# A change to a kernel

A Trainium2 kernel in raw Bass. Each change is traced through the code before it is run; then its result is given, and at the end why.

## The inputs

From the reference program:

~~~python
D_MODEL = 1024
BATCH = 1
SEQ = 512
DEPTH = 1
EPS = 1e-6
ROPE_THETA = 500000.0
ROT_FRAC = 4
GLA_HEADS = 4
GLA_DK = 64
GLA_DV = 128
GLA_GATE_RANK = 16
GLA_TAU = 16.0
GLA_CHUNK = 64
DSA_HEADS = 8
DSA_HD = 64
IDX_HEADS = 8
IDX_DIM = 64
DSA_TOPK_MAX = 256
Q_BLOCK = 128
N_GROUPS = 4
EXPERTS_PER_GROUP = 8
N_EXPERTS = N_GROUPS * EXPERTS_PER_GROUP
EXPERT_TOPK = 2
D_EXPERT = D_MODEL // 4
N_BRANCHES = 2
N_MOD = 6
GLA_QK = GLA_HEADS * GLA_DK
GLA_V = GLA_HEADS * GLA_DV
DSA_W = DSA_HEADS * DSA_HD
IDX_Q = IDX_HEADS * IDX_DIM
SPLIT_SIZES = (GLA_QK, GLA_QK, GLA_V, GLA_V, GLA_GATE_RANK,
               DSA_W, DSA_W, DSA_W, IDX_Q, IDX_DIM, IDX_HEADS,
               N_BRANCHES * D_MODEL)
D_IN = sum(SPLIT_SIZES)
kernel_name = "hybrid_gla_dsa_hmoe_block"
_drawn_inputs = setup_inputs
def setup_inputs(seed: int = 0) -> dict:
    key = jax.random.key(seed)
    ks = jax.random.split(key, 32)
    D = D_MODEL
    def nrm(k, shape, scale):
        return jax.random.normal(k, shape, jnp.float32) * scale
    def gain(k, n):
        return 1.0 + 0.02 * jax.random.normal(k, (DEPTH, n), jnp.float32)
    return {
        "x": nrm(ks[0], (BATCH, SEQ, D), 1.0),
        "c": nrm(ks[1], (BATCH, D), 1.0),
        "positions": jnp.broadcast_to(jnp.arange(SEQ, dtype=jnp.int32), (BATCH, SEQ)),
        "w_ada": nrm(ks[2], (DEPTH, D, N_MOD * D), 0.2 * D ** -0.5),
        "b_ada": nrm(ks[3], (DEPTH, N_MOD * D), 0.02),
        "g_pre_mix": gain(ks[4], D),
        "g_post_mix": gain(ks[5], D),
        "g_pre_ffn": gain(ks[6], D),
        "g_post_ffn": gain(ks[7], D),
        "w_in": nrm(ks[8], (DEPTH, D, D_IN), D ** -0.5),
        "w_gla_a2": nrm(ks[9], (DEPTH, GLA_GATE_RANK, GLA_QK), GLA_GATE_RANK ** -0.5),
        "b_gla_a": nrm(ks[10], (DEPTH, GLA_QK), 0.1),
        "g_gla_out": gain(ks[11], GLA_DV),
        "g_idx_k": gain(ks[12], IDX_DIM),
        "w_proj_gla": nrm(ks[13], (DEPTH, GLA_V, D), GLA_V ** -0.5),
        "w_proj_dsa": nrm(ks[14], (DEPTH, DSA_W, D), DSA_W ** -0.5),
        "w_out": nrm(ks[15], (DEPTH, D, D), D ** -0.5),
        "w_router_g": nrm(ks[16], (DEPTH, D, N_GROUPS), D ** -0.5),
        "b_router_g": nrm(ks[17], (DEPTH, N_GROUPS), 0.01),
        "w_router_e": nrm(ks[18], (DEPTH, D, N_EXPERTS), D ** -0.5),
        "b_router_e": nrm(ks[19], (DEPTH, N_EXPERTS), 0.01),
        "w_e_gate": nrm(ks[20], (DEPTH, N_EXPERTS, D, D_EXPERT), D ** -0.5),
        "w_e_up": nrm(ks[21], (DEPTH, N_EXPERTS, D, D_EXPERT), D ** -0.5),
        "w_e_down": nrm(ks[22], (DEPTH, N_EXPERTS, D_EXPERT, D), D_EXPERT ** -0.5),
    }
def setup_inputs(seed=0):
    import zlib
    import numpy as np
    out = dict(_drawn_inputs(seed))
    spreads = {}
    factors = {'g_pre_mix': 4.93,
     'g_post_mix': 8.0,
     'g_pre_ffn': 2.994,
     'g_post_ffn': 8.0,
     'b_gla_a': 5.221,
     'g_gla_out': 7.908,
     'g_idx_k': 6.909,
     'b_router_g': 5.991,
     'b_router_e': 5.545}
    for name, (base, spread) in spreads.items():
        noise = np.random.default_rng([zlib.crc32(name.encode()), seed]).standard_normal(out[name].shape)
        drawn = base * np.exp(spread * noise) if base else spread * noise
        out[name] = __import__('jax').numpy.asarray(drawn.astype(out[name].dtype))
    for name, factor in factors.items():
        out[name] = (out[name] * factor).astype(out[name].dtype)
    return out
~~~

## The kernel

This version passes the check below. Parts that the changes do not touch are left out, as marked.

~~~python
from contextlib import ExitStack
import numpy as np
import concourse.bass as bass
from concourse import mybir
ALU = mybir.AluOpType
ACT = mybir.ActivationFunctionType
F32 = mybir.dt.float32
F32R = mybir.dt.float32r
BF16 = mybir.dt.bfloat16
I32 = mybir.dt.int32
U32 = mybir.dt.uint32
AX = mybir.AxisListType
P = 128
D = 1024
SEQ = 512
TT = SEQ // P
# ... lines 17 to 61 left out
def layer(nc, x, c, positions, w_ada, b_ada, g_pre_mix, g_post_mix, g_pre_ffn, g_post_ffn, w_in,
# ... lines 63 to 77 left out
    with ExitStack() as ctx:
        place = {}
        def sb(name, shape, dt=F32):
            place[name] = (nc.sbuf_base + 31) // 32 * 32
            return ctx.enter_context(nc.sbuf_tensor(name, shape, dt))
        def rounded(name, n):
            return nc.alloc_sbuf_tensor_at(name + "_r", [P, n], F32R, offset=place[name])
        def sem(name):
            return ctx.enter_context(nc.semaphore(name))
        arena = sb("arena", [P, 4 * WELEM])
        yc = arena[:, 4 * 4096:6 * 4096].rearrange("p (t w n) -> p t w n", t=TT, w=2)
# ... lines 89 to 114 left out
        yb = sig_mem[:, 0:2048].rearrange("p (b n) -> p b n", b=2)
# ... lines 116 to 119 left out
        last_hot = sig_mem[:, 3584:4096].rearrange("p (t n) -> p t n", t=TT)
# ... lines 121 to 132 left out
        gfb = gla_mem[:, 2048:3072]
# ... lines 134 to 162 left out
        st = sb("st", [P, 64])
# ... lines 164 to 177 left out
        rt = rtmp_mem[:, 0:64].rearrange("p (a t) -> p a t", t=TT)
# ... lines 179 to 204 left out
        home = {key: ((0, 1), (3, 2))[n % 2] for n, key in enumerate(split_order)}
# ... lines 206 to 210 left out
        split_at = {key: 4 * n for n, key in enumerate(["h"] + split_order[:8] + ["g", "q"] + split_order[8:])}
# ... lines 212 to 251 left out
        names = ["A0", "A1", "S0", "S1", "T0", "T1", "O", "G"]
        ps, bank = {}, {}
        for n in names:
            ps[n] = ctx.enter_context(nc.psum_tensor("ps" + n, [P, 512], F32))
            bank[n] = Bank(sem(n + "_full"), sem(n + "_free"))
        ld_x = [sem(f"ld_x{t}") for t in range(TT)]
        ld_vec, ld_rows, ld_pos = (sem(n) for n in ("ld_vec", "ld_rows", "ld_pos"))
        ld_small, ld_rt = sem("ld_small"), sem("ld_rt")
        ring_in = [sem(f"ring_in{i}") for i in range(4)]
        ring_out = sem("ring_out")
        const_ready = sem("const_ready")
        vT_ready, rowb_ready, c_ready = sem("vT_ready"), sem("rowb_ready"), sem("c_ready")
        ss_ready, rs_ready, xn_ready = sem("ss_ready"), sem("rs_ready"), sem("xn_ready")
        hraw, h_ready = sem("hraw"), sem("h_ready")
        mrow_ready = sem("mrow_ready")
        sin_in, sin_out, rope_ready = sem("sin_in"), sem("sin_out"), sem("rope_ready")
        stage_in, stage_roped = sem("stage_in"), sem("stage_roped")
        ikw_in, ki_ready, wi_ready = sem("ikw_in"), sem("ki_ready"), sem("wi_ready")
        qiT_ready, kiT_ready, qT_ready, kT_ready, val_ready = (sem(n) for n in ("qiT_ready", "kiT_ready", "qT_ready", "kT_ready", "val_ready"))
        gaT_ready, z_in, zexp_ready, b_ready = (sem(n) for n in ("gaT_ready", "z_in", "zexp_ready", "b_ready"))
        relu_ready, relu_used = sem("relu_ready"), sem("relu_used")
        s_masked, p_exp, p_ready = (sem(n) for n in ("s_masked", "p_exp", "p_ready"))
        pT_ready, ob_ready = [sem("pT_ready0"), sem("pT_ready1")], sem("ob_ready")
        gqk_ready, gv_ready, gs_in, gs_ready = (sem(n) for n in ("gqk_ready", "gv_ready", "gs_in", "gs_ready"))
        ex_in, ex_exp, ex_ready = (sem(n) for n in ("ex_in", "ex_exp", "ex_ready"))
        kN_ready, sc_ready, state_ready, oss_ready, oms_ready, osq_ready, oan_ready, oa_ready = (
            sem(n) for n in ("kN_ready", "sc_ready", "state_ready", "oss_ready", "oms_ready", "osq_ready", "oan_ready", "oa_ready"))
        sig_ready, mix_ready = sem("sig_ready"), sem("mix_ready")
        mixT_ready = [sem("mixT_act"), sem("mixT_dve")]
        h2T_ready = [sem("h2T_dve"), sem("h2T_act")]
        h2g_ready = [sem("h2g_dve"), sem("h2g_act")]
        gd_ready = sem("gd_ready")
        ld_xr = [sem("ld_xr0"), sem("ld_xr1")]
        rss_ready, rms_ready, rsq_ready, x1_ready, xss_ready, xms_ready, xsq_ready, xn2_ready = (
            sem(n) for n in ("rss_ready", "rms_ready", "rsq_ready", "x1_ready", "xss_ready", "xms_ready", "xsq_ready", "xn2_ready"))
        xr_ready = sem("xr_ready")
        out_order = [(0, 0), (0, 1), (1, 0), (1, 1), (2, 0), (3, 0), (2, 1), (3, 1)]
        xn2_stored = [sem("xn2_stored0"), sem("xn2_stored1")]
        ge_in, ge_out, em_ready, pos_ready = (sem(n) for n in ("ge_in", "ge_out", "em_ready", "pos_ready"))
        slot_ready, ada_out, spread_rows = sem("slot_ready"), sem("ada_out"), sem("spread_rows")
        ada_in = [sem("ada_in0"), sem("ada_in1"), sem("ada_in2")]
        we_in, wd_in = [sem(f"we_in{z}") for z in range(3)], [sem(f"wd_in{z}") for z in range(3)]
        mod_stored, ld_ffn = sem("mod_stored"), sem("ld_ffn")
        xg_in = [sem("xg_in0"), sem("xg_in1")]
        idx_set, silu_ready, act_ready, actT_ready, yb_ready = (
            sem(n) for n in ("idx_set", "silu_ready", "act_ready", "actT_ready", "yb_ready"))
        y_stored, yb_act = [sem("y_stored0"), sem("y_stored1")], sem("yb_act")
        yc_in = [sem(f"yc_in{t}") for t in range(TT)]
        fw_ready, fss_ready, fms_ready, fsq_ready, fin_ready, out_done = (
            sem(n) for n in ("fw_ready", "fss_ready", "fms_ready", "fsq_ready", "fin_ready", "out_done"))
        dstep, pstep, h2m_ready, xg_clear = (sem(n) for n in ("dstep", "pstep", "h2m_ready", "xg_clear"))
        c32_ready, lnv_ready, lnq_ready = (sem(n) for n in ("c32_ready", "lnv_ready", "lnq_ready"))
        we_last = [sem("we_last0"), sem("we_last1")]
# ... lines 305 to 311 stand in the diff
        items = [("ada", 0, q) for q in range(4)]
        items += [("in", O_IQ), ("in", O_DK), ("in", O_DQ), ("in", O_DV), ("in", O_GQ), ("in", O_GG), ("in", O_GV)]
        items += [("in", O_BG), ("in", O_BG + D), ("proj", 0), ("in", O_BG + 512), ("in", O_BG + D + 512), ("proj", 1)]
        items += [("out", 0), ("out", 1)]
        item_at = {it: n for n, it in enumerate(items)}
        def slot_of(it):
            if it in splits:
                return splits[it][0]
            return area[ada_spot[it[2]] if it[0] == "ada" else 2]
        def ring_wait(eng, it):
            n = item_at[it]
            extra = sum(1 for m, o in enumerate(items[:n + 1]) if m % 4 == n % 4 and o[0] == "proj")
            eng.wait_ge(ring_in[n % 4], 16 * (n // 4 + 1 + extra))
        def filled(eng, turn, name=None):
            name = name or where[turn]
            eng.wait_ge(bank[name].full, bank[name].at[turn] + 1)
            return ps[name], bank[name].free
        @block.tensor
        def _(pe):
            def take(name, turn):
                n = bank[name].turn(turn)
                if n:
                    pe.wait_ge(bank[name].free, n)
                return ps[name]
            flip = {"T": 0, "A": 0}
            def take_next(kind, turn):
                name = f"{kind}{flip[kind] % 2}"
                flip[kind] += 1
                where[turn] = name
                return take(name, turn), bank[name].full
            pe.wait_ge(const_ready, 1)
            pe.wait_ge(ld_vec, 16 * 7)
            t, full = take_next("T", "vec")
            nc.tensor.transpose(t[:, 0:90], vrows[:, :], ident[0:90, 0:90]).then_inc(full, 1)
            pe.wait_ge(const_ready, 2)
            pe.wait_ge(ld_rows, 16 * 4)
            g = take("G", "rows")
            nc.tensor.matmul(g[:, 0:228], ones[0:1, :], rows[:, :], start=True, stop=True).then_inc(bank["G"].full, 1)
            for k in range(KD):
                t, full = take_next("T", ("x", k))
                for tt in range(TT):
                    if k == 0:
                        pe.wait_ge(xn_ready, tt + 1)
                    last = nc.tensor.transpose(t[:, tt * P:(tt + 1) * P], x_in[:, tt, k * P:(k + 1) * P], ident[:, :])
                last.then_inc(full, 1)
            def ada(grp):
                if grp == 0:
                    pe.wait_ge(c32_ready, 1)
                a, full = take_next("A", ("ada", grp))
                for k in range(KD):
                    it = ("ada", grp, k // 2)
                    if k % 2 == 0:
                        ring_wait(pe, it)
# ... lines 365 to 590 left out
            def gate_rows(dg, tag, names):
                for n, name in enumerate(names):
                    g = take(name, (tag, n))
                    nc.tensor.matmul(g[:, :], ones[:, :], dg[:, n * 512:(n + 1) * 512], start=True, stop=True).then_inc(bank[name].full, 1)
            def branches(n, cb):
                split_wait(("proj", n))
                w = parts(("proj", n), KD)
                for b, key in enumerate(("g", "q")):
# ... lines 599 to 619 left out
            def x1_turn(tt):
                for half in range(2):
                    pe.wait_ge(x1_ready, 2 * tt + half + 1)
                    t, full = take_next("T", ("x1", tt, half))
                    for q in range(4):
                        k = 4 * half + q
# ... lines 626 to 643 left out
            def out_first():
                a = [take_next("A", ("out", 0, n)) for n in range(2)]
                for part in range(2):
                    for n in range(2):
                        split_wait(("out", n))
                        w = parts(("out", n), KD)
                        for k in range(4 * part, 4 * part + 4):
# ... lines 651 to 653 left out
                        if part:
# ... lines 655 to 688 left out
            def slots(tt):
                s = take("S1", "slots") if tt == 0 else ps["S1"]
# ... lines 691 to 703 left out
            def first_rows(tt):
                pe.wait_ge(hot_ready, tt + 1)
                for half in range(2):
                    t = take(f"T{half}", "first_rows") if tt == 0 else ps[f"T{half}"]
                    for q in range(4):
                        last = nc.tensor.matmul(t[:, q * P:(q + 1) * P], x1(tt)[:, (4 * half + q) * P:(4 * half + q + 1) * P], first_hot[:, tt, :], start=(tt == 0 and q == 0), stop=(tt == TT - 1 and q == 3))
                    if tt == TT - 1:
                        last.then_inc(bank[f"T{half}"].full, 1)
# ... lines 712 to 739 left out
            def turn_rows(j, b, loads):
                pe.wait_ge(xg_in[b], 16 * (loads + 1))
                for half in range(2):
                    name = f"T{half}"
                    pe.wait_ge(bank[name].free, base[name] + j)
                    for q in range(4):
                        k = 4 * half + q
                        last = nc.tensor.transpose(ps[name][:, q * P:(q + 1) * P], xg[:, b, k * P:(k + 1) * P], ident[:, :])
                    last.then_inc(bank[name].full, 1)
            def gate_up_product(j, b, z, loads, g, g_turn, half_pair=None):
                pe.wait_ge(bank[g].free, base[g] + g_turn)
                pe.wait_ge(we_in[z], 16 * 4 * (loads + 1))
                for k in range(KD):
# ... lines 753 to 755 left out
                    for q, w in enumerate(gu_sets[z]):
                        gu = w.rearrange("p (g k f) -> p g k f", g=2, k=KD)[:, :, k, :]
                        last = nc.tensor.matmul(ps[g][64 * q:64 * q + 64, :].rearrange("p (g f) -> p g f", g=2), h2g[:, b, k, 64 * q:64 * q + 64], gu,
                                                start=(k == 0), stop=(k == KD - 1))
                last.then_inc(bank[g].full, 1)
            def turn_last_hot():
                pe.wait_ge(hot_ready, TT + 1)
                s = take("S1", "last_hot")
                for tt in range(TT):
                    last = nc.tensor.transpose(s[:, tt * P:(tt + 1) * P], last_hot[:, tt, :], ident[:, :])
                last.then_inc(bank["S1"].full, 1)
            def turn_act(j, b):
                pe.wait_ge(act_ready, j + 1)
                pe.wait_ge(bank["O"].free, base["O"] + j)
                for q in range(2):
                    last = nc.tensor.transpose(ps["O"][:, q * P:(q + 1) * P], aact[:, b, q * P:(q + 1) * P], ident[:, :])
                last.then_inc(bank["O"].full, 1)
            def down_product(j, b, z, loads):
                pe.wait_ge(actT_ready, j + 1)
                pe.wait_ge(wd_in[z], 16 * 2 * (loads + 1))
                for n in range(2):
                    name = f"A{n}"
                    pe.wait_ge(bank[name].free, base[name] + j)
                    for kf in range(2):
                        for q in range(2):
                            last = nc.tensor.matmul(ps[name][64 * q:64 * q + 64, :], actT[:, b, kf, 64 * q:64 * q + 64],
                                                    down_sets[z][q][:, D * kf + 512 * n:D * kf + 512 * (n + 1)], start=(kf == 0), stop=(kf == 1))
                    last.then_inc(bank[name].full, 1)
            for j in range(NPAIR):
                gate_up_product(j, j % 2, j % 3, j // 3, MOE_G[j % 2], j // 2, j - (NPAIR - 2) if j >= NPAIR - 2 else None)
                if j == 0:
                    all_ranks()
                if j == 2:
                    more_slots()
                if j == NPAIR - 1:
                    pe.wait_ge(slot_ready, 2)
                    n_ov = pe.value_load(ovi[0:1, NOV:NOV + 1], min_val=0, max_val=NOV // 2)
                if 0 < j <= OWN_DOWN:
                    turn_act(j - 1, (j - 1) % 2)
                if j < NPAIR - 1:
                    turn_rows(j + 1, (j + 1) % 2, j // 2)
                if 0 < j <= OWN_DOWN:
                    down_product(j - 1, (j - 1) % 2, (j - 1) % 3, (j - 1) // 3)
                if j == 4:
                    turn_last_hot()
                if j >= OWN_DOWN:
                    turn_act(j, j % 2)
                    down_product(j, j % 2, j % 3, j // 3)
            with pe.If(n_ov > 0):
                with pe.Fori(0, n_ov) as v:
                    turn_rows(NPAIR + v, 0, NPAIR // 2 - 1 + v)
                    gate_up_product(NPAIR + v, 0, 1, OV_LOADS + v, "G", NPAIR // 2 + v)
                    turn_act(NPAIR + v, 0)
                    down_product(NPAIR + v, 0, 1, OV_LOADS + v)
            def last_part(tt):
                for half, (name, turns) in enumerate(sum_banks[tt]):
                    if name == "S1":
                        take("S1", "sum")
                    else:
# ... lines 815 to 832 stand in the diff
        @block.sync
        def _(sp):
            for tt in range(TT):
                sp.dma_start(x_in[:, tt, :], x_v[:, tt, :]).then_inc(ld_x[tt], 16)
            vecs = (g_pre_mix, g_pre_ffn, g_post_mix, g_post_ffn)
            for n, v in enumerate(vecs):
                sp.dma_start(vrows[8 * n:8 * n + 8, :], v[0].rearrange("(k p) -> k p", p=P)).then_inc(ld_vec, 16)
            sp.dma_start(vrows[32:34, :], b_gla_a[0].rearrange("(k p) -> k p", p=P)).then_inc(ld_vec, 16)
            sp.dma_start(vrows[34:42, :], c[0].rearrange("(k p) -> k p", p=P)).then_inc(ld_vec, 16)
            sp.dma_start(vrows[42:90, :], b_ada[0].rearrange("(k p) -> k p", p=P)).then_inc(ld_vec, 16)
            def load(n):
                it = items[n]
                if n >= 4:
                    sp.wait_ge(ring_out, {4: 1, 5: 2, 6: 3, 18: 15}.get(n, n - 1))
                dst, s = slot_of(it), ring_in[n % 4]
                if it[0] == "ada":
                    grp, q = it[1:]
                    sp.dma_start(dst.rearrange("p (k n) -> p k n", k=2), ada_v[:, 2 * q:2 * q + 2, grp * 2048:(grp + 1) * 2048]).then_inc(s, 16)
                elif it[0] == "in":
                    sp.dma_start(dst.rearrange("p (k n) -> p k n", k=KD), win_v[:, :, it[1]:it[1] + 512]).then_inc(s, 16)
                elif it[0] == "proj":
                    w = dst.rearrange("p (b k n) -> p b k n", b=2, k=4)
                    for b, src in enumerate((pg_v, pd_v)):
                        sp.dma_start(w[:, b, :, :], src[:, :, it[1] * 512:(it[1] + 1) * 512]).then_inc(s, 16)
                else:
                    sp.dma_start(dst.rearrange("p (k n) -> p k n", k=KD), wo_v[:, :, it[1] * 512:(it[1] + 1) * 512]).then_inc(s, 16)
            for n in range(4):
                load(n)
            load(4)
            load(5)
            sp.dma_start(w_small[:, :, 0:RANK], win_v[:, :, O_GA:O_GA + RANK]).then_inc(ld_small, 16)
            sp.dma_start(w_small[:, :, RANK:NS], win_v[:, :, O_IK:O_IK + 72]).then_inc(ld_small, 16)
            sp.dma_start(a2[:, :], w_gla_a2[0]).then_inc(ld_small, 16)
            def ada_load(m):
                if m == 2:
                    sp.wait_ge(h_ready, KD)
                if m >= 3:
                    sp.wait_ge(ada_out, m - 2)
                sp.dma_start(adab[m % 3], ada_v[:, m % KD, (1 + m // KD) * 2048:(2 + m // KD) * 2048]).then_inc(ada_in[m % 3], 16)
            for n in list(range(6, 17)) + [18, 17]:
                if n == 6:
                    for m in range(6):
                        ada_load(m)
                if n == 7:
                    for m in range(6, 2 * KD):
                        ada_load(m)
                load(n)
                if n == 8:
                    sp.dma_start(w_rt[:, :, 0:GROUPS], w_router_g[0].rearrange("(k p) n -> p k n", p=P)).then_inc(ld_rt, 16)
                    sp.dma_start(w_rt[:, :, GROUPS:], w_router_e[0].rearrange("(k p) n -> p k n", p=P)).then_inc(ld_rt, 16)
            def gate_up(z, q, e):
                for n, src in enumerate((weg_v, weu_v)):
                    dst = gu_sets[z][q][:, 2048 * n:2048 * (n + 1)]
                    sp.dma_start(dst, src[bass.ds(e, 1), :, :].rearrange("a p n -> p (a n)")).then_inc(we_in[z], 16)
            def first_gate_up(q):
                for n, src in enumerate((w_e_gate, w_e_up)):
# ... lines 889 to 926 left out
            for j in range(NPAIR - 2, NPAIR):
                z = j % 3
                sp.wait_ge(bank[MOE_G[(j - 3) % 2]].full, moe_base[MOE_G[(j - 3) % 2]] + (j - 3) // 2 + 1)
                for half in range(2):
                    part = slice(1024 * half, 1024 * (half + 1))
                    for q in range(2):
                        for n, src in enumerate((weg_v, weu_v)):
                            sp.dma_start(gu_sets[z][q][:, 2048 * n:2048 * (n + 1)][:, part], src[2 * j + q][:, part]).then_inc(we_last[j - (NPAIR - 2)] if half else we_in[z], 16)
# ... lines 935 to 946 left out
            for tt in range(TT):
                sp.dma_start(yc[:, tt, :, :], y_v[tt]).then_inc(yc_in[tt], 16)
# ... lines 949 to 951 left out
            for half in range(2):
                part = slice(512 * half, 512 * (half + 1))
                sp.wait_ge(fin_ready, TT + half)
                sp.dma_start(out_v[:, TT - 1, part], x1(TT - 1)[:, part]).then_inc(out_done, 16)
            sp.wait_ge(out_done, 16 * (TT + 1))
        @block.gpsimd
        def _(pool):
            def step(ins):
                pstep_n[0] += 1
                ins.then_inc(pstep, 1)
                pool.wait_ge(pstep, pstep_n[0])
# ... lines 963 to 1009 left out
            for n, src in enumerate((g_pre_ffn[0], b_ada[0, 3 * D:4 * D], b_ada[0, 4 * D:5 * D], mod_dram[0], mod_dram[1])):
# ... lines 1011 to 1051 left out
            def scatter(column, b):
                pool.indirect_dma_start(out=y_dram, out_offset=bass.IndirectOffsetOnAxis(ap=column, axis=0), in_=yb[:, b, :], in_offset=None,
# ... lines 1054 to 1082 left out
        def _(act):
            scratch = kv[:, 0:D]
            for tt in range(TT):
                act.wait_ge(ld_x[tt], 16)
                nc.scalar.activation(scratch[:, 0:D], x_in[:, tt, :], ACT.Square, accum_out=st[:, tt:tt + 1]).then_inc(ss_ready, 1)
# ... lines 1088 to 1112 left out
            def split_hi(key, q=None):
                src, _, hi = splits[key]
                part = slice(None) if q is None else slice(1024 * q, 1024 * (q + 1))
                nc.scalar.copy(hi[:, part], src[:, part]).then_inc(hi_ready, 4 if q is None else 1)
# ... lines 1117 to 1209 left out
            def sigmoid(half, ab, tt):
                turn = (("in", O_BG + ab * D + 512 * half), tt)
                if half:
                    act.wait_ge(mix_ready, tt + 1)
                simple(turn, sig[:, ab, tt, :], sig_ready, half * 2 * TT + ab * TT + tt + 1, func=ACT.Sigmoid)
# ... lines 1215 to 1223 left out
            def gla_squares(ch):
                for h in range(GLA_H):
                    o, _ = filled(act, ("o", ch), "GO"[h % 2])
                    r = h // 2
                    nc.scalar.activation(gscr, o[:, r * P:(r + 1) * P], ACT.Square, accum_out=st[:, 16 + h:17 + h]).then_inc(oss_ready, 1)
# ... lines 1229 to 1231 left out
            for u in range(NU + 1):
# ... lines 1233 to 1239 left out
                if u < NU:
                    for hh in range(2):
                        act.wait_ge(s_masked, 2 * u + hh + 1)
                        z = 4 * (u % 2)
                        nc.scalar.activation(prob[:, u % 2, hh, 0:n], prob[:, u % 2, hh, 0:n], ACT.Exp, bias=sm[:, hh, z:z + 1],
                                             scale=-1.0, accum_out=sm[:, hh, z + 2:z + 3]).then_inc(p_exp, 1)
# ... lines 1246 to 1298 left out
            for ab, key in enumerate((("in", O_BG + D + 512), ("proj", 1))):
# ... lines 1300 to 1309 left out
            def out_squares(tt, n):
                a, _ = filled(act, ("out", tt, n))
                nc.scalar.activation(scratch[:, 0:512], a[:, :], ACT.Square, accum_out=st[:, 29:30] if n else st[:, 56 + tt:57 + tt]).then_inc(rss_ready, 1)
# ... lines 1313 to 1316 left out
            def squares(tt):
# ... lines 1318 to 1320 left out
                nc.scalar.activation(scratch[:, 0:D], x1(tt), ACT.Square, accum_out=st[:, 33:34]).then_inc(xss_ready, 1)
                act.wait_ge(xss_ready, tt + 1)
            def turned(tt):
                if tt >= 2:
                    filled(act, ("lg", tt - 2), "G")
                for half in range(2) if tt == TT - 1 else (1,):
                    t, free = filled(act, ("x1", tt, half))
                    nc.scalar.copy(h2T[:, tt % 2, 4 * half:4 * half + 4, :], t[:, :].rearrange("p (k n) -> p k n", k=4)).then_inc(h2T_ready[half], 1)
                    act.wait_ge(h2T_ready[half], tt + 1)
# ... lines 1330 to 1373 left out
            def gate_copy():
                filled(act, "slots", "S1")
                act.wait_ge(hot_ready, TT)
                for n in range(2):
                    g, free = filled(act, ("gf", n), f"A{n}")
                    nc.scalar.copy(gfb[:, n * 512:(n + 1) * 512], g[:, :]).then_inc(free, 1)
            def rows_taken(j, b, scale=scale2, shift=shift2):
                act.wait_ge(bank["T1"].full, moe_base["T1"] + j + 1)
                for q in range(4):
                    shifted(h2g[:, b, 4 + q, :], ps["T1"][:, q * P:(q + 1) * P], 4 + q, h2g_ready[1], scale, shift)
                act.wait_ge(h2g_ready[1], 4 * j + 4)
                act.sem_inc(bank["T1"].free, 1)
            def gate_silu(j, b, g, g_turn):
                act.wait_ge(bank[g].full, moe_base[g] + g_turn + 1)
                nc.scalar.activation(gact[:, b, :], ps[g][:, 0:DE], ACT.Silu).then_inc(silu_ready, 1)
            def act_taken(j, b):
                act.wait_ge(bank["O"].full, moe_base["O"] + j + 1)
                nc.scalar.copy(actT[:, b, :, :], ps["O"][:, 0:DE].rearrange("p (k n) -> p k n", k=2)).then_inc(actT_ready, 1)
                act.wait_ge(actT_ready, j + 1)
                act.sem_inc(bank["O"].free, 1)
            def y_right(j, b, stores):
                act.wait_ge(bank["A1"].full, moe_base["A1"] + j + 1)
                if stores is not None:
                    act.wait_ge(y_stored[b], 16 * stores)
                nc.scalar.copy(yb[:, b, 512:1024], ps["A1"][:, :]).then_inc(yb_act, 1)
                act.wait_ge(yb_act, j + 1)
                act.sem_inc(bank["A1"].free, 1)
            rows_taken(0, 0, scale_n, shift_n)
            act.wait_ge(ge_in, 1)
            nc.scalar.activation(gp[:, :, 0:GROUPS], gp[:, :, 0:GROUPS], ACT.Exp)
            nc.scalar.activation(rt[:, 4, :], rt[:, 3, :], ACT.Exp).then_inc(ge_out, 1)
            for j in range(NPAIR):
                if j:
                    rows_taken(j, j % 2)
                if j == 2:
                    act.wait_ge(yb_ready, 1)
                if 2 <= j <= OWN_DOWN + 1:
                    y_right(j - 2, j % 2, (j - 1) // 2 if j >= 3 else None)
                if j > OWN_DOWN:
                    y_right(j - 1, (j - 1) % 2, j // 2)
                if j == NPAIR - 1:
                    n_ov = act.value_load(ovi[0:1, NOV:NOV + 1], min_val=0, max_val=NOV // 2)
                gate_silu(j, j % 2, MOE_G[j % 2], j // 2)
                if j == 0:
                    gate_copy()
                if 0 < j <= OWN_DOWN:
                    act_taken(j - 1, (j - 1) % 2)
                if j >= OWN_DOWN:
                    act_taken(j, j % 2)
            y_right(NPAIR - 1, 1, NPAIR // 2)
            with act.If(n_ov > 0):
                with act.Fori(0, n_ov) as v:
                    rows_taken(NPAIR + v, 0)
                    gate_silu(NPAIR + v, 0, "G", NPAIR // 2 + v)
                    act_taken(NPAIR + v, 0)
                    y_right(NPAIR + v, 0, NPAIR // 2 + v)
            scratch2 = stage_mem[:, 0:D]
            def first_choice(tt):
# ... lines 1432 to 1441 stand in the diff
                    nc.scalar.activation(scratch2[:, 512 * half:512 * (half + 1)], ps[name][:, :], ACT.Square, accum_out=st[:, n:n + 1]).then_inc(fms_ready, 1)
            def rooted(tt):
# ... lines 1444 to 1458 stand in the diff
            def step(ins):
                dn[0] += 1
                ins.then_inc(dstep, 1)
                dve.wait_ge(dstep, dn[0])
            V = nc.vector
            def rsqrt_in(dst, src, n):
                return V.tensor_scalar(dst, src, 1.0 / n, EPS, ALU.mult, ALU.add)
            t, free = filled(dve, "vec")
            V.tensor_copy(vT[:, :], t[:, 0:90]).then_inc(vT_ready, 1)
            dve.wait_ge(vT_ready, 1)
            dve.sem_inc(free, 1)
            dve.wait_ge(ld_pos, 16)
            step(V.tensor_copy(posf[:, :], posi[:, :]))
            for j in range(HALF):
                freq = float(np.power(np.float32(THETA), np.float32(-j * 2.0 / ROT)))
                V.tensor_scalar(rope[:, 0, :, j], posf[:, :], freq, None, ALU.mult).then_inc(sin_in, 1)
            dve.wait_ge(sin_in, HALF)
            magic = 1.5 * 2 ** 23
            step(V.tensor_scalar(rope[:, 1, :, :], rope[:, 0, :, :], 1 / (2 * np.pi), magic, ALU.mult, ALU.add))
            step(V.tensor_scalar(rope[:, 1, :, :], rope[:, 1, :, :], magic, None, ALU.subtract))
            rest = 2 * np.pi
            for bits in (2 ** 8, 2 ** 18, None):
                part = round(rest * bits) / bits if bits else rest
                rest -= part
                step(V.scalar_tensor_tensor(rope[:, 0, :, :], rope[:, 1, :, :], -part, rope[:, 0, :, :], ALU.mult, ALU.add))
            V.tensor_scalar(rope[:, 0, :, :], rope[:, 0, :, :], 3.1415925, -3.1415925, ALU.min, ALU.max).then_inc(sin_in, 1)
            dve.wait_ge(ss_ready, TT)
            rsqrt_in(st[:, 4:8], st[:, 0:4], D).then_inc(rs_ready, 1)
            dve.wait_ge(ss_ready, TT + 1)
            step(V.reciprocal(st[:, 12:16], st[:, 8:12]))
            for tt in range(TT):
                V.tensor_scalar(x_in[:, tt, :], x_in[:, tt, :], st[:, 12 + tt:13 + tt], None, ALU.mult).then_inc(xn_ready, 1)
            dve.wait_ge(c_ready, 1)
            V.tensor_tensor(c32[:, :, :], vT[:, 34:42].unsqueeze(2).broadcast_to([P, KD, 32]), cs[:, :].unsqueeze(2).broadcast_to([P, KD, 32]), ALU.mult).then_inc(c32_ready, 1)
            dve.wait_ge(sin_out, 2)
            step(V.tensor_tensor(rope[:, 1, :, :], rope[:, 2, :, :], rope[:, 2, :, :], ALU.mult))
            step(V.tensor_scalar(rope[:, 2, :, :], rope[:, 1, :, :], -2.0, 1.0, ALU.mult, ALU.add))
            step(V.tensor_scalar(nsin[:, :, :], rope[:, 3, :, :], -1.0, None, ALU.mult))
            dve.sem_inc(rope_ready, 1)
            g, free = filled(dve, "rows", "G")
            V.tensor_copy(rowb[:, :], g[:, 0:228]).then_inc(rowb_ready, 1)
            dve.wait_ge(rowb_ready, 1)
            dve.sem_inc(free, 1)
            for k in range(1, KD, 2):
                t, free = filled(dve, ("x", k))
                step(V.tensor_copy(hT[:, k, :], t[:, :]))
                dve.sem_inc(free, 1)
            def mod_take(grp):
                t, free = filled(dve, ("mod", grp))
                step(V.tensor_tensor(modT[:, grp, :].rearrange("p (j q) -> p j q", q=4), t[:, :].rearrange("p (q j r) -> p j q r", q=4, j=4)[:, :, :, 0],
                                     vT[:, 42 + 16 * grp:58 + 16 * grp].rearrange("p (j q) -> p j q", q=4), ALU.add))
                dve.sem_inc(free, 1)
# ... lines 1511 to 1516 left out
            def split_lo(key, q=None):
                src, lo, hi = splits[key]
                part = slice(None) if q is None else slice(1024 * q, 1024 * (q + 1))
                dve.wait_ge(hi_ready, split_at[key] + (4 if q is None else q + 1))
                V.tensor_tensor(lo[:, part], src[:, part], hi[:, part], ALU.subtract).then_inc(lo_ready, 4 if q is None else 1)
# ... lines 1522 to 1570 left out
            def some(n):
                for _ in range(n):
# ... lines 1573 to 1575 left out
            for n in range(3 * PAIRS):
# ... lines 1577 to 1601 left out
                if n == 8:
                    dve.wait_ge(zexp_ready, 2)
                    for r in range(2):
                        step(V.scalar_tensor_tensor(zz[:, 3, r, :], zz[:, 0, r, :], 0.0, zz[:, 2, r, :], ALU.min, ALU.subtract))
                        for ch in range(TT):
                            cut = slice(ch * P, (ch + 1) * P)
# ... lines 1608 to 1652 left out
            def gla_norm(ch):
# ... lines 1654 to 1660 left out
                for h in range(GLA_H):
                    name, r = "GO"[h % 2], h // 2
                    V.scalar_tensor_tensor(oan[:, h * P:(h + 1) * P], ps[name][:, r * P:(r + 1) * P], st[:, 36 + h:37 + h],
# ... lines 1664 to 1672 left out
            for u in range(NU + 1):
# ... lines 1674 to 1679 left out
                if u < TT * PAIRS:
                    for hh in range(2):
# ... lines 1682 to 1685 left out
                        V.tensor_tensor_reduce(out=prob[:, u % 2, hh, 0:w], in0=s[:, 0:w], in1=hidden, scale=-HD ** -0.5, scalar=3e38,
                                               op0=ALU.add, op1=ALU.min, accum_out=sm[:, hh, z:z + 1]).then_inc(s_masked, 1)
# ... lines 1688 to 1723 left out
            def gate_take(tag, dst):
                for n, name in enumerate(("G", "O")):
# ... lines 1726 to 1773 left out
            def residual(tt):
# ... lines 1775 to 1777 left out
                for n in range(2):
                    part = slice(n * 512, (n + 1) * 512)
                    V.scalar_tensor_tensor(x1(tt)[:, part], x1(tt)[:, part], st[:, 32:33], xres[:, tt % 2, part], ALU.mult, ALU.add).then_inc(x1_ready, 1)
# ... lines 1781 to 1873 left out
            step(V.tensor_tensor(rt[:, 3, :], etop[:, :, 1], etop[:, :, 0], ALU.subtract))
# ... lines 1875 to 1910 left out
            def more_experts():
# ... lines 1912 to 1914 left out
                step(V.memset(yb[:, 1, :], 0.0))
                dve.sem_inc(slot_ready, 1)
            def choice_weights():
                dve.wait_ge(ge_out, 1)
                step(V.tensor_reduce(rt[:, 7, :], gp[:, :, 0:GROUPS], AX.X, ALU.add))
                step(V.tensor_scalar(rt[:, 8, :], rt[:, 4, :], 1.0, None, ALU.add))
                step(V.tensor_tensor(rt[:, 7, :], rt[:, 7, :], rt[:, 8, :], ALU.mult))
                step(V.reciprocal(rt[:, 9, :], rt[:, 7, :]))
                step(V.tensor_tensor(rt[:, 10, :], rt[:, 9, :], rt[:, 4, :], ALU.mult))
            def last_slots():
                for tt in range(TT):
                    for w in range(2):
                        part = last_hot[:, tt, :] if w == 0 else last_two
                        step(V.tensor_scalar(part, iota_lo[:, :], last_pos[:, w, tt:tt + 1], rt[:, 9 + w, tt:tt + 1], ALU.is_equal, ALU.mult))
                    step(V.tensor_tensor(last_hot[:, tt, :], last_hot[:, tt, :], last_two, ALU.add))
                dve.sem_inc(hot_ready, 1)
            def last_turned():
                s, free = filled(dve, "last_hot", "S1")
                step(V.tensor_copy(last_hot[:, :, :], s[:, :].rearrange("p (t n) -> p t n", t=TT)))
                dve.sem_inc(free, 1)
            def rows_taken(j, b, scale=scale2, shift=shift2):
                dve.wait_ge(bank["T0"].full, moe_base["T0"] + j + 1)
                for q in range(4):
                    shifted(h2g[:, b, q, :], ps["T0"][:, q * P:(q + 1) * P], q, h2g_ready[0], scale, shift)
                dve.wait_ge(h2g_ready[0], 4 * j + 4)
                dve.sem_inc(bank["T0"].free, 1)
            def gated(j, b, g, g_turn):
                dve.wait_ge(silu_ready, j + 1)
                dve.wait_ge(bank[g].full, moe_base[g] + g_turn + 1)
                V.tensor_tensor(aact[:, b, :].rearrange("p (k q) -> p q k", k=2), gact[:, b, :].rearrange("p (q k) -> p q k", k=2),
                                ps[g][:, DE:2 * DE].rearrange("p (q k) -> p q k", k=2), ALU.mult).then_inc(act_ready, 1)
                dve.wait_ge(act_ready, j + 1)
                dve.sem_inc(bank[g].free, 1)
            def y_left(j, b, stores):
                dve.wait_ge(bank["A0"].full, moe_base["A0"] + j + 1)
                if stores is not None:
                    dve.wait_ge(y_stored[b], 16 * stores)
                V.tensor_copy(yb[:, b, 0:512], ps["A0"][:, :]).then_inc(yb_ready, 1)
                dve.wait_ge(yb_ready, j + 1)
                dve.sem_inc(bank["A0"].free, 1)
            rows_taken(0, 0, scale_n, shift_n)
            for j in range(3):
                if j:
                    rows_taken(j, j % 2)
                if j < 2:
                    gated(j, j, MOE_G[j], 0)
            more_positions()
            for j in range(2, NPAIR):
                if j > 2:
                    rows_taken(j, j % 2)
                if j <= OWN_DOWN + 1:
                    y_left(j - 2, j % 2, (j - 1) // 2 if j >= 3 else None)
                if j > OWN_DOWN:
                    y_left(j - 1, (j - 1) % 2, j // 2)
                if j == NPAIR - 1:
                    n_ov = dve.value_load(ovi[0:1, NOV:NOV + 1], min_val=0, max_val=NOV // 2)
                gated(j, j % 2, MOE_G[j % 2], j // 2)
                if j == 2:
                    more_experts()
                    choice_weights()
                if j == 3:
                    last_slots()
                if j == 5:
                    last_turned()
            y_left(NPAIR - 1, 1, NPAIR // 2)
            with dve.If(n_ov > 0):
                with dve.Fori(0, n_ov) as v:
                    rows_taken(NPAIR + v, 0)
                    gated(NPAIR + v, 0, "G", NPAIR // 2 + v)
# ... lines 1984 to 2009 stand in the diff
                step(V.reciprocal(st[:, 12 + tt:13 + tt], st[:, 8 + tt:9 + tt]))
# ... lines 2011 to 2026 stand in the diff
        "w_e_gate", "w_e_up", "w_e_down"]
_OUTS = [((1, SEQ, D), "float32")]
def kernel(**inputs):
    import numpy as _np
    import concourse.bacc as _bacc
    from concourse import mybir as _mybir
    from concourse.bass_utils import run_bass_kernel_spmd as _run
    nc = _bacc.Bacc("TRN2", target_bir_lowering=False, num_devices=1)
    arrays, args = {}, []
    for name in _INS:
        a = _np.ascontiguousarray(inputs[name])
        arrays[f"in_{name}_dram"] = a
        args.append(nc.dram_tensor(f"in_{name}_dram", a.shape, _mybir.dt.from_np(a.dtype), kind="ExternalInput").ap())
    for i, (shape, dtype) in enumerate(_OUTS):
        dt = _mybir.dt.from_np(_np.dtype(dtype))
        args.append(nc.dram_tensor(f"out_{i}_dram", shape, dt, kind="ExternalOutput").ap())
    layer(nc, *args)
    r = _run(nc, [arrays], core_ids=[0])
    got = tuple(r.results[0][f"out_{i}_dram"] for i in range(len(_OUTS)))
    return got[0]
~~~

## The check

Each version is built for the chip and then run in the instruction-level simulator with its race detector on. The run must end, and the outputs must be finite and agree with the reference within bounds. A version can fail by a data race, a semaphore race, a deadlock, NaN or inf, wrong values, a read of memory that it has not written, or a refusal by the build. The simulator fills memory that was never written with NaN and refuses most reads of bytes that still belong to an earlier tile.

## Change 1, to the kernel above

~~~diff
--- before.py
+++ after.py
@@ -305,7 +305,7 @@
         fsq_in, ex_sub = sem("fsq_in"), sem("ex_sub")
         hot_ready = sem("hot_ready")
         hi_ready, lo_ready = sem("hi_ready"), sem("lo_ready")
-        sum_ready, sum_full = sem("sum_ready"), sem("sum_full")
+        sum_full = sem("sum_full")
         where, moe_base = {}, {}
         sum_banks = ((("T0", NPAIR), ("T1", NPAIR)), (("S1", None), ("G", NPAIR // 2)), (("O", NPAIR), ("S0", NPAIR // 2)), (("A0", NPAIR), ("A1", NPAIR)))
         block = ctx.enter_context(nc.Block())
@@ -815,18 +815,17 @@
                         pe.wait_ge(bank[name].free, base[name] + turns + (0 if name == "S0" else n_ov))
                     if half:
                         pe.wait_ge(yb_act, NPAIR)
-                    last = nc.tensor.matmul(ps[name][:, :], last_hot[:, tt, :], yb[:, 1, 512 * half:512 * (half + 1)], start=True, stop=(tt == 0))
-                if tt == 0:
-                    last.then_inc(sum_full, 1)
+                    nc.tensor.matmul(ps[name][:, :], last_hot[:, tt, :], yb[:, 1, 512 * half:512 * (half + 1)], start=True, stop=False)
             def other_part(tt):
                 pe.wait_ge(fss_ready, tt + 1)
                 for half, (name, _) in enumerate(sum_banks[tt]):
                     last = nc.tensor.matmul(ps[name][:, :], ident[:, :], yc[:, tt, 0, 512 * half:512 * (half + 1)], start=False, stop=True)
                 last.then_inc(sum_full, 1)
             pe.wait_ge(yb_ready, NPAIR)
-            for tt in range(3):
+            for tt in range(2):
                 last_part(tt)
-            other_part(1)
+                other_part(tt)
+            last_part(2)
             last_part(3)
             other_part(2)
             other_part(3)
@@ -1432,10 +1431,6 @@
                 act.wait_ge(yc_in[tt], 16)
                 nc.scalar.activation(yc[:, tt, 0, :], yc[:, tt, 0, :], ACT.Copy, scale=rt[:, 9, tt:tt + 1]).then_inc(fw_ready, 1)
             def square(tt):
-                if tt == 0:
-                    act.wait_ge(sum_ready, 1)
-                    nc.scalar.activation(scratch2, yc[:, tt, 0, :], ACT.Square, accum_out=st[:, tt:tt + 1]).then_inc(fms_ready, 1)
-                    return
                 act.wait_ge(sum_full, tt + 1)
                 for half, (name, _) in enumerate(sum_banks[tt]):
                     n = tt + 20 * half
@@ -1444,15 +1439,11 @@
                 act.wait_ge(fsq_in, tt + 1)
                 nc.scalar.activation(st[:, 8 + tt:9 + tt], st[:, 4 + tt:5 + tt], ACT.Sqrt).then_inc(fsq_ready, 1)
             nc.scalar.activation(st[:, 44:45], st[:, 34:35], ACT.Sqrt)
-            first_choice(0)
-            first_choice(1)
-            square(0)
-            first_choice(2)
-            rooted(0)
-            first_choice(3)
-            for tt in range(1, TT):
+            for tt in range(TT):
                 square(tt)
                 rooted(tt)
+                if tt < 2:
+                    first_choice(tt + 2)
         @block.vector
         def _(dve):
             dn = [0]
@@ -1984,26 +1975,21 @@
                     y_left(NPAIR + v, 0, NPAIR // 2 + v)
             def both_choices(tt):
                 y = yc[:, tt, :, :]
-                dve.wait_ge(fw_ready, tt + 1)
+                if tt < 2:
+                    dve.wait_ge(yc_in[tt], 16)
+                    step(V.tensor_scalar(y[:, 0, :], y[:, 0, :], rt[:, 9, tt:tt + 1], None, ALU.mult))
+                else:
+                    dve.wait_ge(fw_ready, tt - 1)
                 V.scalar_tensor_tensor(y[:, 0, :], y[:, 1, :], rt[:, 10, tt:tt + 1], y[:, 0, :], ALU.mult, ALU.add).then_inc(fss_ready, 1)
-            def add_last(tt):
+            def scaled(tt):
                 dve.wait_ge(fss_ready, tt + 1)
                 dve.wait_ge(sum_full, tt + 1)
                 for half, (name, _) in enumerate(sum_banks[tt]):
-                    y = yc[:, tt, 0, 512 * half:512 * (half + 1)]
-                    step(V.tensor_tensor(y, ps[name][:, :], y, ALU.add))
-                dve.sem_inc(sum_ready, 1)
-            def scaled(tt):
-                if tt == 0:
-                    step(V.tensor_tensor(yc[:, tt, 1, :], yc[:, tt, 0, :], gfb, ALU.mult))
-                else:
-                    for half, (name, _) in enumerate(sum_banks[tt]):
-                        part = slice(512 * half, 512 * (half + 1))
-                        step(V.tensor_tensor(yc[:, tt, 1, part], ps[name][:, :], gfb[:, part], ALU.mult))
+                    part = slice(512 * half, 512 * (half + 1))
+                    step(V.tensor_tensor(yc[:, tt, 1, part], ps[name][:, :], gfb[:, part], ALU.mult))
             def root(tt):
-                dve.wait_ge(fms_ready, 2 * tt + 1)
-                if tt:
-                    step(V.tensor_tensor(st[:, tt:tt + 1], st[:, tt:tt + 1], st[:, 20 + tt:21 + tt], ALU.add))
+                dve.wait_ge(fms_ready, 2 * tt + 2)
+                step(V.tensor_tensor(st[:, tt:tt + 1], st[:, tt:tt + 1], st[:, 20 + tt:21 + tt], ALU.add))
                 rsqrt_in(st[:, 4 + tt:5 + tt], st[:, tt:tt + 1], D).then_inc(fsq_in, 1)
             def final(tt):
                 dve.wait_ge(fsq_ready, tt + 1)
@@ -2011,16 +1997,12 @@
                 for part in (slice(0, D),) if tt < TT - 1 else (slice(0, 512), slice(512, D)):
                     V.scalar_tensor_tensor(x1(tt)[:, part], yc[:, tt, 1, part], st[:, 12 + tt:13 + tt], x1(tt)[:, part], ALU.mult, ALU.add).then_inc(fin_ready, 1)
             both_choices(0)
-            add_last(0)
             both_choices(1)
-            scaled(0)
-            both_choices(2)
-            root(0)
-            final(0)
-            both_choices(3)
-            for tt in range(1, TT):
+            for tt in range(TT):
+                scaled(tt)
                 root(tt)
-                scaled(tt)
+                if tt < 2:
+                    both_choices(tt + 2)
                 final(tt)
 _INS = ["x", "c", "positions", "w_ada", "b_ada", "g_pre_mix", "g_post_mix", "g_pre_ffn", "g_post_ffn", "w_in", "w_gla_a2", "b_gla_a",
         "g_gla_out", "g_idx_k", "w_proj_gla", "w_proj_dsa", "w_out", "w_router_g", "b_router_g", "w_router_e", "b_router_e",
~~~

### Trace

1. The hunks in order.
- H1: drops semaphore `sum_ready`.
- H2 (PE): `last_part` always uses `stop=False` and no longer increments `sum_full`. New order: last0, other0, last1, other1, last2, last3, other2, other3. Touches banks T0/T1, S1/G, O/S0, A0/A1, `yc`, `fss_ready`, `sum_full`.
- H3 (ACT): `square(0)` loses its special case and reads T0/T1 into `st[:, 0]` and `st[:, 20]`; `fms_ready`.
- H4 (ACT): order becomes square, rooted, then `first_choice(tt + 2)` for tt < 2; `first_choice(0)` and `first_choice(1)` are removed; `fw_ready`.
- H5 (DVE): `both_choices` scales `yc[:, tt, 0, :]` itself for tt < 2; `add_last` is removed; `scaled` waits on `fss_ready` and `sum_full` and reads PSUM for every tt; `root` waits on `fms_ready >= 2*tt + 2`.
- H6 (DVE): order becomes both0, both1, then scaled, root, both(tt+2), final.

2. Counts. `sum_full`: one increment per `other_part`, in order 0, 1, 2, 3, giving 1 to 4; `square` and `scaled` wait for tt+1. `fss_ready`: both0, both1, both2, both3 give 1 to 4; `other_part(tt)` waits for tt+1. `fw_ready`: first_choice(2) gives 1, first_choice(3) gives 2; both2 waits for 2-1 = 1, both3 for 3-1 = 2. `fms_ready`: two increments per square, 2, 4, 6, 8; root waits for 2, 4, 6, 8. `fsq_in`, `fsq_ready` and `fin_ready` (1, 2, 3, then 4 and 5, matching SP's `TT + half`) are unchanged. Each semaphore keeps one producer engine, and every count agrees.

3. Is there a cycle? both0 and both1 need only `yc_in[0]`, `yc_in[1]`. They release other0 and other1, hence `sum_full` 1 and 2. DVE scaled0 passes; ACT square0 gives fms 2; root0 gives fsq_in 1; rooted0 gives fsq_ready 1; first_choice(2) gives fw 1; both2 gives fss 3; final0 passes. For tt = 1: scaled1, square1 (fms 4), root1, rooted1, first_choice(3), both3 (fss 4). PE other2 and other3 then give `sum_full` 3 and 4. For tt = 3: square3 gives fms 8, root3, rooted3, final3. The chain completes.

4. PSUM accumulation for tt = 0. last0 writes T0 and T1 with `start=True`, other0 adds `ident @ yc[:, 0, 0, :]` with `start=False, stop=True`. No other start touches those banks in between. The sum equals what `add_last(0)` formed. Values hold, and `st[:, 20]` is written by square0 before root0 reads it behind fms 2.

5. The new DVE scaling. `dve.wait_ge(yc_in[tt], 16)` covers the DMA, `step` orders the in-place multiply before the `scalar_tensor_tensor`, and `rt[:, 9, :]` was written earlier on DVE under `step` in `choice_weights`. fp32 SBUF operands with a [P, 1] scalar are legal. For tt = 2, 3 DVE reaches `yc_in` through `fw_ready`. Closed.

6. Who reads a bank once `sum_full` rises? ACT `square(tt)`: `act.wait_ge(sum_full, tt + 1)`, then `activation(scratch2[...], ps[name][:, :], ACT.Square, ...)` for both banks. DVE `scaled(tt)`: `dve.wait_ge(sum_full, tt + 1)`, then `tensor_tensor(yc[:, tt, 1, part], ps[name][:, :], gfb[:, part], ALU.mult)` for the same banks, all 128 partitions.

7. What ordered these two before? The old loop ran `root(tt)` then `scaled(tt)`. For tt = 1 the old root waited for `fms_ready >= 3`: one from square0 plus two from square1, so both ACT reads of S1 and G had completed before DVE read them. The old scaled(0) read SBUF only, and the old square(0) too; DVE was the only reader of T0/T1. The passing version therefore never had two engines on one bank with nothing to order them.

8. What orders them now? The loop runs `scaled(tt)` before `root(tt)`, so the `fms_ready` wait comes after the DVE PSUM reads. At tt = 0, DVE finishes both1 and waits on `sum_full >= 1`; ACT finishes the dummy Sqrt and waits on `sum_full >= 1`. One increment releases both, and both read T0 first, then T1. `scaled` waits only on `fss_ready` and `sum_full`; square waits only on `sum_full`. No semaphore links ACT's read to DVE's read in either direction.

9. The later trips. tt = 1 (S1, G): ACT reaches square1 after first_choice(2); DVE reaches scaled1 after final0, which waited on `fsq_ready >= 1`, an ACT point before square1. Unordered again. tt = 3 (A0, A1): scaled3 follows final2, synchronised only up to rooted2, and square3 follows rooted2. Unordered as well.

10. Is read against read a fault? The Trainium skill, "PSUM — Partial Sum Buffer", states that two different engines on the same bank and quadrant at once raise `PSUM_COLLISION`, ScalarE read against VectorE read included, and that colliding readers mostly get wrong data; its rule is to guard PSUM by bank with semaphores. The access pair of step 8 is exactly that case, first on T0.

11. `scratch2` on ACT. The old square0 wrote all of `scratch2`, the new one writes two disjoint halves. Consecutive squares rewrite the same halves with `rooted` between them, which waits on `fsq_in >= tt+1`; that increment follows root's `fms_ready >= 2*tt + 2`, so the earlier writes are complete. Ordered.

12. Waits removed with `first_choice(0)`, `first_choice(1)` and the `sum_ready` branch: `yc_in[0]`, `yc_in[1]` and `sum_ready` on ACT. ACT no longer touches `yc[:, 0]` or `yc[:, 1]`. Its first writes in square0, to `scratch2` and `st[:, 0]`, `st[:, 20]`, now follow `sum_full >= 1`, which lies behind fss 1 and DVE's both0, so earlier DVE work under waits is covered. Earlier users of `stage_mem` are in lines left out.

13. `scaled` writes `yc[:, tt, 1, :]`, which both(tt) read; `dve.wait_ge(fss_ready, tt + 1)` closes that. PE's other(tt) reads only `yc[:, tt, 0, :]`. `final(tt)` reads the slice after the `step` waits.

14. Weighing. Counts agree, no deadlock arises, values are right in dataflow terms, and no operand is illegal. The one fault is the unordered ACT and DVE access to the same PSUM banks, present on every schedule as a missing ordering and met first on T0 at tt = 0. The forecast is a PSUM bank conflict reported as a data race; a pass would need the detector to accept two reading engines on one bank.

Verdict before the run: it fails with a data race (chance of passing: 14 in 100).

### Result

The version failed with a data race.

~~~text
PsumBankConflict: PSUM bank conflict (core 0): Activation READ(psT0) and the earlier DVE READ(psT0) both use PSUM bank 4, partitions 0-31, and nothing orders them: the earlier instruction is DVE instruction #796 and engine Activation is only synchronized with DVE instructions through #793.
Prior Instruction I-7752 : DVE TensorTensor wait:S[sum_full]>=1 out=[dt.float32@arena_set+17408:[[24576, 128], [1, 512]]] in=[dt.float32@psT0_set:[[512, 128], [1, 512]], dt.float32@gla_mem_set+2048:[[3072, 128], [1, 512]]] op=AluOpType.mult  update:S[dstep]++1
Current Instruction I-5758 : ACT Activation wait:S[sum_full]>=1 out=[dt.float32@qs_mem_set+2048:[[4096, 128], [1, 512]], dt.float32@st_set:[[64, 128], [1, 1]]] in=[dt.float32@psT0_set:[[512, 128], [1, 512]], 0, 1, 0] func=ActivationFunctionType.Square  update:S[fms_ready]++1
~~~

## Trying a fix

Step 8 found this: DVE #796, the first `scaled(0)` multiply, and ACT `square(0)` both read psT0, bank 4, after `sum_full` 1, while ACT knows DVE only through #793. The repair needs ACT's two reads finished first; `root(tt)` already waits for `fms_ready`, covering every pair of banks.

~~~diff
--- before.py
+++ after.py
@@ -2000,6 +2000,6 @@
             both_choices(1)
             for tt in range(TT):
+                root(tt)
                 scaled(tt)
-                root(tt)
                 if tt < 2:
                     both_choices(tt + 2)
~~~

`root(tt)` waits for `fms_ready` 2, 4, 6 and 8, which counts both squares of each `tt`, so each DVE read of the banks follows ACT's reads. `square(tt)` waits only for `sum_full`, so the swap closes no cycle, and `final(tt)` still comes after both. Counts stay as they were. The remaining risk is a second conflict hidden behind this first one, likely only in the moved PE products or the earlier use of `stage_mem`; that weighs little. Chance of passing: 91 in 100.

The patched version passed the check.

The pass confirms that the missing order was the fault, and shows no second conflict behind it; the patched version was not run on a chip. It is a cure, since `fms_ready` puts both squares before either multiply. It gives up the overlap of the first bank's multiply with the second bank's square; a wait per half inside `scaled(tt)` would keep that. The forecast's risk at `stage_mem` rested on left-out lines.

## Why change 1 failed

The rule comes from the Trainium skill, "PSUM — Partial Sum Buffer": two engines may not access one bank and quadrant at once, even if both only read. Before the change, `root(tt)` came first for tt from 1 on and its `fms_ready` wait covered both squares; at tt = 0 ScalarE squared SBUF data. A chip would be harmed whenever the reads overlap: mostly wrong data and an error status (not run).

The trace in hindsight. The forecast of a data race was right, and by the real cause. Step 8 decided it, with step 7 on the lost protection and step 10 on the rule. The result settles the doubt in step 14: the detector does not accept two reading engines on one bank when nothing orders them. The pairs of step 9 were not reported, since the run stopped at the first conflict. By the code they have the same fault, and so has the pair O and S0 at tt = 2; the patched version's order covers all of them. Step 12 left earlier users of `stage_mem` open; the patched version keeps that place unchanged and passed.

To carry over. When a change reorders or adds accesses by two different engines to one PSUM bank and 32-partition quadrant, reads included, check that a semaphore orders the two against each other. A shared wait on the matmul's semaphore releases two readers at once and does not order them against each other.
